# A change to a kernel

A Trainium2 kernel in Tile. Each change is traced through the code before it is run; then its result is given, and at the end why.

## The inputs

From the reference program:

~~~python
D_MODEL = 1024
BATCH = 1
SEQ = 256
DEPTH = 1
MIX_WIDTH = D_MODEL
SGU_GROUPS = 4
SGU_CH = D_MODEL // 8
SGU_WIDTH = SGU_GROUPS * SGU_CH
CHUNK = 128
DIFF_HEADS = 4
DIFF_QK_DIM = D_MODEL // 16
DIFF_V_DIM = 2 * DIFF_QK_DIM
DIFF_QK_WIDTH = DIFF_HEADS * 2 * DIFF_QK_DIM
DIFF_WIDTH = DIFF_HEADS * DIFF_V_DIM
Q_BLOCK = 128
IN_WIDTH = 2 * SGU_WIDTH + 2 * DIFF_QK_WIDTH + DIFF_WIDTH
MEM_LEN = 256
MEM_HEADS = 4
MEM_HEAD_DIM = D_MODEL // MEM_HEADS
MEM_WIDTH = MEM_HEADS * MEM_HEAD_DIM
N_GROUPS = 4
EXPERTS_PER_GROUP = 8
N_EXPERTS = N_GROUPS * EXPERTS_PER_GROUP
TOP_K = 2
D_EXPERT = D_MODEL // 2
EXPERT_BLOCK = 128
RMS_EPS = 1e-6
LN_EPS = 1e-5
N_MIXERS = 2
ATT_HEADS = 8
ATT_HEAD_DIM = D_MODEL // ATT_HEADS
MOBA_BLOCK = 256
MOBA_TOPK = 3
MOBA_QUERY_CHUNK = 32
MLSTM_HEADS = 8
MLSTM_DV = D_MODEL // MLSTM_HEADS
MLSTM_DQK = MLSTM_DV // 2
MLSTM_CHUNK = 64
GATE_SOFTCAP = 15.0
D_FF = 4 * D_MODEL
N_ATTN_LAYERS = (DEPTH + N_MIXERS - 1) // N_MIXERS
def setup_inputs(seed=0):
    out = dict(first_inputs(seed))
    for name, value in second_inputs(seed + 1).items():
        if name != "x":
            out[name + "_2"] = value
    return out
def setup_inputs(seed=0):
    import zlib
    import numpy as np
    out = dict(_drawn_inputs(seed))
    spreads = {}
    factors = {'sgu_ln_b': 3.914,
     'lambda_k1': 4.558,
     'lambda_q2': 4.616,
     'norm_xq': 2.844,
     'norm_mem': 3.618,
     'b_router_group': 50.016,
     'b_router_expert': 30.916,
     'norm_ffn': 3.055}
    for name, (base, spread) in spreads.items():
        noise = np.random.default_rng([zlib.crc32(name.encode()), seed]).standard_normal(out[name].shape)
        drawn = base * np.exp(spread * noise) if base else spread * noise
        out[name] = __import__('jax').numpy.asarray(drawn.astype(out[name].dtype))
    for name, factor in factors.items():
        out[name] = (out[name] * factor).astype(out[name].dtype)
    return out
~~~

## The kernel

This version passes the check below. Parts that the changes do not touch are left out, as marked.

~~~python
from contextlib import ExitStack
import concourse.bass as bass
import concourse.tile as tile
from concourse import mybir
from concourse._compat import with_exitstack
from concourse.bass import ds
F32 = mybir.dt.float32
F32R = mybir.dt.float32r
BF = mybir.dt.bfloat16
I32 = mybir.dt.int32
U32 = mybir.dt.uint32
AF = mybir.ActivationFunctionType
OP = mybir.AluOpType
AX = mybir.AxisListType
NEG = -1.0e30
RMS_EPS = 1e-6
LN_EPS = 1e-5
MAGIC = float(0x5F3759DF)
LAMBDA_INIT = 0.8 - 0.6
CAP = 64
NE = 32
STRIDE = 256
RAW = 6
RAW2 = 2
SPL = 6
POOLQ = (1,)
LEAD, S0, S1, S2, S3 = 5, 2, 3, 3, 4
UNITS = (0, 1, 4, 5, 6, 7, 2, 3)
class K:
    def __init__(self, tc, I, out):
        self.tc = tc
        self.nc = tc.nc
        self.I = I
        self.out = out
        self.raw2 = None
        self.turn = 0
    def raw_tile(self):
        t = self.turn % (RAW + RAW2)
        self.turn += 1
        pool = self.raw if self.raw2 is None or t < RAW else self.raw2
        return pool.tile([128, 2048], F32, name="raw")
# ... lines 42 to 44 left out
def rsqrt(k, v, n, scale=None):
    nc = k.nc
    seed = small(k, n, "rqi", dt=I32)
    nc.vector.tensor_scalar(seed, v.bitcast(I32), -0.5, MAGIC, op0=OP.mult, op1=OP.add)
    r0 = seed.bitcast(F32)
    y, w, u = small(k, n, "rqy"), small(k, n, "rqw"), small(k, n, "rqu")
    r = small(k, n, "rqr", 6)
    if n == 1:
        nc.vector.scalar_tensor_tensor(y, r0, v, r0, op0=OP.mult, op1=OP.mult)
        nc.vector.tensor_scalar(w, y, -1.0, None, op0=OP.add)
        nc.vector.tensor_scalar(u, y, C4, C3 - C4, op0=OP.mult, op1=OP.add)
        t = small(k, 1, "rqt")
        nc.vector.tensor_scalar(t, u, w, C2, op0=OP.mult, op1=OP.add)
        rw = small(k, 1, "rqx")
        if scale is not None:
            rs = small(k, 1, "rqs")
            nc.vector.tensor_mul(rs, r0, scale)
            r0 = rs
        nc.vector.tensor_mul(rw, r0, w)
        t2 = small(k, 1, "rqt")
        nc.vector.tensor_scalar(t2, t, w, C1, op0=OP.mult, op1=OP.add)
        nc.vector.tensor_scalar(r, t2, rw, r0, op0=OP.mult, op1=OP.add)
        return r
    nc.vector.tensor_mul(y, r0, r0)
    nc.vector.tensor_mul(y, y, v)
    nc.vector.tensor_scalar(w, y, -1.0, None, op0=OP.add)
    nc.vector.tensor_scalar(u, w, C4, C3, op0=OP.mult, op1=OP.add)
    nc.vector.tensor_mul(u, u, w)
    nc.vector.scalar_tensor_tensor(u, u, C2, w, op0=OP.add, op1=OP.mult)
    nc.vector.scalar_tensor_tensor(u, u, C1, w, op0=OP.add, op1=OP.mult)
    nc.vector.scalar_tensor_tensor(r, u, 1.0, r0, op0=OP.add, op1=OP.mult)
    return r
class Chunk:
# ... lines 78 to 103 stand in the diff
        hi, lo = self.parts[u // 2]
        s = slice((u % 2) * 512, (u % 2) * 512 + 512)
        return hi[:, s], lo[:, s]
def cols(w, c0):
    return w[:, c0:c0 + 512].rearrange("(kt p) n -> p kt n", p=128)
def rows(w, r0):
    return w[r0:r0 + 512, :].rearrange("(ft p) n -> p ft n", p=128)
def tok(tb):
    return slice(tb * 128, tb * 128 + 128)
def half(n):
    return slice(n * 512, n * 512 + 512)
def mm3(nc, out, lhs, rhs, start, stop):
    (lh, ll), (rh, rl) = lhs, rhs
    nc.tensor.matmul(out, lh, rh, start=start, stop=False, skip_group_check=True)
    nc.tensor.matmul(out, lh, rl, start=False, stop=False, skip_group_check=True)
    nc.tensor.matmul(out, ll, rh, start=False, stop=stop, skip_group_check=True)
def token_major(k, xT, chunk, in_turn=False):
    xh, xl = xT
    ps = [k.acc.tile([128, 512], F32, name="acc") for _ in range(2)]
    order = [(kt, tb) for kt in UNITS for tb in range(2)]
    if in_turn:
        order.sort(key=lambda o: o[1])
    for kt, tb in order:
        t = tok(tb)
        mm3(k.nc, ps[tb], (xh[:, kt, t], xl[:, kt, t]), chunk.unit(kt), kt == UNITS[0], kt == UNITS[-1])
    return ps
def feature_major(k, xT, chunk, pool):
    xh, xl = xT
    for pair in range(2):
        ps = pool.tile([128, 2, 256], F32, name="acc" if pool is k.acc else "wk")
        for r in range(2):
            f = tok(2 * pair + r)
            for kt in UNITS:
                wh, wl = chunk.unit(kt)
                mm3(k.nc, ps[:, r], (wh[:, f], wl[:, f]), (xh[:, kt], xl[:, kt]),
                    kt == UNITS[0], kt == UNITS[-1])
        yield pair, ps
def load_gain(k, name):
    gb = k.pa.tile([128, 1024], F32, name="gb", bufs=2)
    src = k.I[name]
    k.nc.gpsimd.dma_start(gb, bcast_rows(src, 1024))
    return gb
def small(k, n, name, bufs=4, dt=F32):
    return k.sm.tile([128, n], dt, name=name if n <= 2 else name + "8", bufs=bufs if n <= 2 else 2)
def mean_sq(k, src, junk=None):
    m = small(k, 1, "ms", 8)
    if junk is None:
        junk = k.wk.tile([128, 512], F32, name="wk")
    k.nc.scalar.activation(junk, src, AF.Square, scale=1.0 / 32, accum_out=m)
    return m
def rms(k, parts):
    v = small(k, 1, "rv")
    if len(parts) == 1:
        k.nc.vector.tensor_scalar(v, parts[0], RMS_EPS, None, op0=OP.add)
    else:
        k.nc.vector.tensor_scalar(v, parts[0], parts[1], RMS_EPS, op0=OP.add, op1=OP.add)
    return rsqrt(k, v, 1)
def diagonal(k, r):
    diag = k.pa.tile([128, 128], F32, name="diag", bufs=2)
    k.nc.vector.tensor_scalar(diag, k.ident, r, None, op0=OP.mult)
    return diag
def split_T(k, y, xT, tb, r=None, halves=(0, 1)):
    nc = k.nc
    xh, xl = xT
    diag = k.ident if r is None else diagonal(k, r)
    for q in halves:
        ps = k.wk.tile([128, 4, 128], F32, name="wk")
        for j in range(4):
            nc.tensor.matmul(ps[:, j], y[:, tok(4 * q + j)], diag, start=True, stop=True)
        d = (slice(None), slice(4 * q, 4 * q + 4), tok(tb))
        nc.scalar.activation(xh[d], ps, AF.Copy)
        nc.vector.tensor_sub(xl[d], ps, xh[d].bitcast(F32))
def new_T(k):
    xh = k.pa.tile([128, 8, 256], F32R, name="hTh", bufs=2)
    xl = k.pa.tile([128, 8, 256], F32R, name="hTl", bufs=2)
    return xh, xl
def project_add(k, xT, w, gb, perm=False):
    nc, x = k.nc, k.x
    y = k.pa.tile([128, 2, 1024], F32, name="big8", bufs=1)
    parts = [[], []]
    for n in range(2):
        c = Chunk(k, cols(w, n * 512))
        for tb, ps in enumerate(token_major(k, xT, c, in_turn=(n == 1))):
            xs = x[:, tb, half(n)]
            nc.vector.tensor_add(xs, xs, ps)
            parts[tb].append(mean_sq(k, xs))
            gs = gb[:, half(n)]
            ys = y[:, tb, half(n)]
            if perm:
                ys = y[:, tb].rearrange("t (kt p) -> t p kt", kt=8)[:, n * 64:n * 64 + 64]
                xs, gs = (v.rearrange("t (p kt) -> t p kt", kt=8) for v in (xs, gs))
            nc.vector.tensor_mul(ys, xs, gs)
    return y, parts
def setup(k, const):
    nc, I = k.nc, k.I
    x = const.tile([128, 2, 1024], F32, name="x")
    for tb in range(2):
        nc.sync.dma_start(x[:, tb], I["x"][0, tok(tb), :])
    k.x = x
    ident = const.tile([128, 128], F32, name="ident")
    nc.gpsimd.memset(ident, 1.0)
    nc.gpsimd.affine_select(ident, ident, pattern=[[-1, 128]], compare_op=OP.is_equal, fill=0.0,
                            base=0, channel_multiplier=1)
    k.ident = ident
    di = k.pa.tile([128, 384], I32, name="gb", bufs=2)
# ... lines 209 to 216 left out
def softmax_parts(k, s, n, p):
    nc = k.nc
    nm = small(k, n, "nm")
    nc.vector.tensor_reduce(nm, s, axis=AX.X, op=OP.max, negate=True)
    sm = small(k, n, "sme")
    for i in range(n):
        nc.scalar.activation(p[:, i], s[:, i], AF.Exp, bias=nm[:, i:i + 1],
                             accum_out=sm[:, i:i + 1])
# ... lines 225 to 227 left out
def first_mixers(k):
    nc, tc, I = k.nc, k.tc, k.I
    x = k.x
    with ExitStack() as ctx:
# ... lines 232 to 237 left out
        hT = new_T(k)
        y = k.pa.tile([128, 2, 1024], F32, name="big8", bufs=1)
        gmix = k.pa.tile([128, 1024], F32, name="gb", bufs=2)
        nc.sync.dma_start(gmix, bcast_rows(I["norm_mix"], 1024))
        for tb in range(2):
            parts = [mean_sq(k, x[:, tb, half(n)]) for n in range(2)]
# ... lines 244 to 247 left out
        for tb, ps in enumerate(token_major(k, hT, c)):
# ... lines 249 to 251 left out
        for j, ps in feature_major(k, hT, c, k.acc):
            nc.scalar.activation(qT[:, 2 * j:2 * j + 2], ps, AF.Copy, scale=64 ** -0.5)
        gmem = k.pa.tile([128, 1024], F32, name="gb", bufs=2)
        nc.sync.dma_start(gmem, bcast_rows(I["norm_mem"], 1024))
        mem = k.pa.tile([128, 2, 1024], F32, name="big8", bufs=1)
# ... lines 257 to 272 left out
        for j, ps in feature_major(k, hT, c, k.acc):
# ... lines 274 to 277 left out
        nc.vector.tensor_reduce(ls, lt, axis=AX.X, op=OP.add)
# ... lines 279 to 285 left out
        for tb in range(2):
            parts = [mean_sq(k, mem[:, tb, half(n)]) for n in range(2)]
# ... lines 288 to 296 left out
                sp = k.wk.tile([128, 384], F32, name="wk")
# ... lines 298 to 309 left out
        po = []
        def diff_values(h):
            if not po:
                po.extend(k.acc.tile([128, 4, 128], F32, name="acc") for _ in range(2))
            p = S[h][:, 0]
            pt = k.wk.tile([128, 384], F32, name="wk")
# ... lines 316 to 326 left out
        for tb, ps in enumerate(token_major(k, hT, c)):
# ... lines 328 to 341 left out
        for tb in range(2):
# ... lines 343 to 347 left out
        for j, ps in feature_major(k, hT, c, k.acc):
# ... lines 349 to 362 left out
        for j, _ in enumerate(mem_k(0)):
# ... lines 364 to 377 left out
        pw = k.wk.tile([128, 512], F32, name="wk")
# ... lines 379 to 382 left out
        for tb in range(2):
            t = tok(tb)
            sp = k.wk.tile([128, 4, 128], F32, name="wk")
# ... lines 386 to 392 left out
        for _ in mem_k(1):
            pass
        for qb in range(2):
            o = os[qb]
            nc.vector.tensor_mul(o, o, ro[:, qb * 4:qb * 4 + 4, None].to_broadcast([128, 4, 128]))
            pt = k.wk.tile([128, 4, 128], F32, name="wk")
            for h in range(4):
                nc.tensor.transpose(pt[:, h], o[:, h], k.ident)
            t = tok(qb)
            nc.scalar.activation(mh[:, 4:8, t], pt, AF.Copy, scale=subln)
            nc.vector.scalar_tensor_tensor(ml[:, 4:8, t], pt, subln, mh[:, 4:8, t].bitcast(F32),
                                           op0=OP.mult, op1=OP.subtract)
        def mem_v(n):
            c = Chunk(k, cols(wkv, 1024 + n * 512))
            t = a4([128, 2, 512])
            vm.append(t)
            for tb, ps in enumerate(token_major(k, mT, c)):
                nc.scalar.activation(t[:, tb], ps, AF.Copy)
        def mem_q(n, hq):
            c = Chunk(k, cols(I["w_q_mem"][0], n * 512))
            t = a4([128, 4, 256])
            qm.append(t)
            for j, ps in feature_major(k, hq, c, k.acc):
                nc.scalar.activation(t[:, 2 * j:2 * j + 2], ps, AF.Copy, scale=256 ** -0.5)
        y, parts = project_add(k, (mh, ml), I["w_out"][0], gxq)
        hq = new_T(k)
        for tb in range(2):
            split_T(k, y[:, tb], hq, tb, rms(k, parts[tb]))
# ... lines 421 to 423 left out
        def scores(h):
            for qb in range(2):
                sp = k.wk.tile([128, 1, 256], F32, name="wk")
                for d in range(2):
                    f = 2 * h + d
                    nc.tensor.matmul(sp[:, 0], qm[f // 4][:, f % 4, tok(qb)], kmT[f // 4][:, f % 4],
# ... lines 430 to 434 left out
        oT = []
        def attend(h):
            if not oT:
                oT.extend(new_T(k))
            oh, ol = oT
            pT = t2([128, 2, 256])
            for qb in range(2):
                pt = k.wk.tile([128, 2, 128], F32, name="wk")
                for mb in range(2):
                    nc.tensor.transpose(pt[:, mb], PR[h, qb][:, 0, tok(mb)], k.ident)
                nc.scalar.activation(pT[:, :, tok(qb)], pt, AF.Copy)
            po = k.wk.tile([128, 2, 256], F32, name="wk")
            for d in range(2):
                f = 2 * h + d
                for mb in range(2):
                    nc.tensor.matmul(po[:, d], vm[f // 4][:, mb, tok(f % 4)], pT[:, mb],
                                     start=(mb == 0), stop=(mb == 1))
            nc.scalar.activation(oh[:, 2 * h:2 * h + 2], po, AF.Copy)
            nc.vector.tensor_sub(ol[:, 2 * h:2 * h + 2], po, oh[:, 2 * h:2 * h + 2].bitcast(F32))
        scores(0)
        scores(1)
        attend(0)
        attend(1)
        mem_q(1, hq)
        scores(2)
        scores(3)
        mem_v(1)
        attend(2)
        attend(3)
    return tuple(oT)
def route_tables(k, R):
    nc, I = k.nc, k.I
    mp = rp = R.mp
    ii = rp.tile([128, 2, 64], I32, name="ii")
# ... lines 469 to 475 stand in the diff
    ri = rp.tile([128, NE], I32, name="ri")
    nc.gpsimd.iota(ri[0:64], pattern=[[STRIDE, NE]], base=0, channel_multiplier=1)
    nc.gpsimd.iota(ri[64:128], pattern=[[STRIDE, NE]], base=0, channel_multiplier=1)
    R.rowid = rowid = mp.tile([128, NE], F32, name="rowid")
    nc.vector.tensor_copy(rowid, ri)
    gi = rp.tile([128, 16], I32, name="gi")
    nc.gpsimd.iota(gi, pattern=[[2 * STRIDE, 16]], base=0, channel_multiplier=0)
    gbase = rp.tile([128, 16], F32, name="gbase")
    nc.vector.tensor_copy(gbase, gi)
    R.fold = fold = mp.tile([128, 64], F32, name="fold")
    nc.vector.tensor_copy(fold[0:64], k.ident[0:64, 0:64])
    nc.vector.tensor_copy(fold[64:128], k.ident[64:128, 64:128])
    tri = rp.tile([128, 128], BF, name="tri")
    nc.gpsimd.memset(tri, 1.0)
    nc.gpsimd.affine_select(tri, tri, pattern=[[1, 128]], compare_op=OP.is_gt, fill=0.0,
                            base=0, channel_multiplier=-1)
# ... lines 492 to 607 stand in the diff
                                           op0=OP.mult, op1=OP.add)
        ovs = rp.tile([128, 1], F32, name="ovs")
        nc.vector.tensor_reduce(ovs, ov, axis=AX.XY, op=OP.add)
        pf = k.wk.tile([1, 128], F32, name="wk")
        nc.tensor.transpose(pf, ovs, k.ident)
# ... lines 613 to 619 stand in the diff
    nc, tc, I = k.nc, k.tc, k.I
    x = k.x
    wg, wu, wd = I["w_gate"][0], I["w_up"][0], I["w_down"][0]
    R = Routing()
    with ExitStack() as ctx:
        R.mp = mp = ctx.enter_context(tc.tile_pool(name="moe", bufs=1))
        R.rp = mp
        R.P = mp.tile([128, 2, 256], F32, name="P")
        R.sidm = mp.tile([128, 2, 2, 16], F32, name="sidm")
        R.wc = mp.tile([128, NE], F32, name="wc")
        R.wov = mp.tile([128, 2, NE], F32, name="wov")
        R.flag = mp.tile([1, 1], I32, name="flag")
        k.raw2 = R.raw2 = ctx.enter_context(tc.tile_pool(name="raw2", bufs=RAW2))
# ... lines 633 to 640 stand in the diff
            else:
                src = wd[e].rearrange("(p ft) n -> p ft n", p=128)
            return Chunk(k, src, split=False)
# ... lines 644 to 658 stand in the diff
            for tb in range(2):
                s0, s1 = (R.sidm[:, tb, i, g:g + 1] if g else R.sid[:, tb, i:i + 1] for i in range(2))
                d0 = mp.tile([128, 128], F32, name="d0", bufs=2)
                if g == 0:
                    nc.vector.tensor_scalar(d0, R.iof, s0, None, op0=OP.is_equal)
                    nc.vector.scalar_tensor_tensor(D[:, tb], R.iof, s1, d0, op0=OP.is_equal, op1=OP.add)
                else:
                    d1 = mp.tile([128, 128], F32, name="d1", bufs=1)
                    nc.gpsimd.tensor_scalar(d0, R.iof, s0, None, op0=OP.is_equal)
                    nc.gpsimd.tensor_scalar(d1, R.iof, s1, None, op0=OP.is_equal)
                    nc.gpsimd.tensor_tensor(D[:, tb], d0, d1, op=OP.add)
            xg = k.pa.tile([128, 2, 8, 2, 64], F32R, name="hTh", bufs=2)
            XG[g] = xg, D
        def gather(g, q):
            xg, D = XG[g]
            ps = k.wk.tile([128, 4, 128], F32, name="wk")
            for j in range(4):
                for tb in range(2):
                    nc.tensor.matmul(ps[:, j], R.h[:, tb, tok(4 * q + j)], D[:, tb],
                                     start=(tb == 0), stop=(tb == 1))
            src = ps.rearrange("p kt (e s) -> p e kt s", e=2)
            hi, lo = (xg[:, :, 4 * q:4 * q + 4, i] for i in range(2))
            nc.scalar.activation(hi, src, AF.Copy)
            nc.vector.tensor_sub(lo, src, hi.bitcast(F32))
        def gu(e, chunk):
            ps = k.wk.tile([128, 512], F32, name="wk")
            xg = XG[e // 2][0]
            for kt in UNITS:
                st = xg[:, e % 2, kt].rearrange("p h s -> p (h s)")
                for i, w in enumerate(chunk.unit(kt)):
# ... lines 689 to 698 stand in the diff
                    for i, y in enumerate((yh, yl)):
                        nc.tensor.matmul(macc[tb][n], dt[:, tok(tb)], y[:, half(n)], start=False,
                                         stop=(e == NE - 1 and i == 1), skip_group_check=True)
        gsb = {}
        def gate(e):
            ps = gu(e, chunks.pop((e, 0)))
# ... lines 705 to 721 stand in the diff
                split(S0)
                u = mp.tile([128, 512], F32, name="usb", bufs=2)
                nc.vector.tensor_copy(u, ps)
                if pend is not None:
                    scatter(*pend)
                split(S1)
                pt = k.wk.tile([128, 2, 4, 64], F32, name="wk")
                for i, t in enumerate((gsb[e], u)):
                    for f in range(4):
                        nc.tensor.matmul(pt[:, i, f], t[:, f:512:4], R.fold, start=True, stop=True)
                sg = mp.tile([128, 4, 64], F32, name="sg", bufs=2)
                nc.scalar.activation(sg, pt[:, 0], AF.Silu)
                a = mp.tile([128, 4, 64], F32, name="a", bufs=2)
                nc.vector.tensor_mul(a, sg, pt[:, 1])
                ahl = mp.tile([128, 4, 2, 64], F32R, name="ahl", bufs=2)
                nc.vector.tensor_copy(ahl[:, :, 0], a)
                nc.vector.tensor_sub(ahl[:, :, 1], a, ahl[:, :, 0].bitcast(F32))
                g = e // 2 + 1
                if g < NE // 2:
                    gather(g, e % 2)
# ... lines 742 to 747 stand in the diff
                for u in UNITS:
                    f, n = divmod(u, 2)
                    st = ahl[:, f].rearrange("p a b -> p (a b)")
                    for i, w in enumerate(c.unit(u)):
                        nc.tensor.matmul(py[n], st, w, start=(u < 2 and i == 0),
                                         stop=(u in UNITS[-2:] and i == 1), skip_group_check=True)
                t0 = mp.tile([128, 2, 256], F32, name="t0", bufs=1)
                nc.gpsimd.tensor_scalar(t0, R.P, R.rowid[:, e:e + 1], None, op0=OP.is_equal)
                dt = mp.tile([128, 256], F32R, name="dt", bufs=2)
                nc.gpsimd.tensor_tensor(dt, t0[:, 0], t0[:, 1], op=OP.add)
                if e % 2 == 1 and g + 1 < NE // 2:
                    one_hots(g + 1)
                split(12 - S0 - S1 - S2 - S3)
                y8 = k.pa.tile([128, 2, 1024], F32R, name="hTl", bufs=2)
                yh, yl = y8[:, 0], y8[:, 1]
                for n in range(2):
                    s = half(n)
                    nc.scalar.activation(yh[:, s], py[n], AF.Copy, scale=R.wc[:, e:e + 1])
                    nc.vector.scalar_tensor_tensor(yl[:, s], py[n], R.wc[:, e:e + 1], yh[:, s].bitcast(F32),
                                                   op0=OP.mult, op1=OP.subtract)
                pend = (e, dt, yh, yl)
                if e == 0:
                    gf = load_gain(k, "norm_final")
                    g1 = load_gain(k, "norm_mix_pre_2")
                    nc.gpsimd.tensor_tensor(g1, g1, gf, op=OP.mult)
        scatter(*pend)
        k.raw2 = None
        wq = I["attn_w_qkv_2"][0]
        ahead = [Chunk(k, cols(wq, c0), split=(c0 == 0)) for c0 in (0, 1024, 2048)]
        spill(k, R, macc)
    return macc, gf, g1, ahead
def spill(k, R, macc):
    nc, tc, I = k.nc, k.tc, k.I
    n_over = nc.values_load(R.flag[0:1, 0:1], min_val=0, max_val=512)
    with tc.If(n_over > 0):
        hT = k.pa.tile([128, 8, 256], F32, name="hTl", bufs=2)
        for kt in range(8):
            ps = k.wk.tile([128, 256], F32, name="wk")
            for tb in range(2):
                nc.tensor.transpose(ps[:, tok(tb)], R.h[:, tb, tok(kt)], k.ident)
            nc.scalar.activation(hT[:, kt], ps, AF.Copy)
        with tc.For_i(0, NE, 1) as e:
            def half_load(name, j):
                w = R.raw2.tile([128, 2048], F32, name="raw")
                src = I[name][0][ds(e, 1)].rearrange("o (p a) n -> p (o a) n", p=128)
# ... lines 793 to 795 left out
            pg = [[k.wk.tile([128, 512], F32, name="wk") for _ in range(2)] for _ in range(2)]
            for i, name in enumerate(("w_gate", "w_up")):
                for j in range(2):
                    w = half_load(name, j)
                    for kt in range(4):
                        for tb in range(2):
                            nc.tensor.matmul(pg[tb][i], hT[:, 4 * j + kt, tok(tb)], w[:, half(kt)],
                                             start=(j == 0 and kt == 0), stop=(j == 1 and kt == 3))
            aT = []
            for tb in range(2):
                a = R.mp.tile([128, 512], F32, name="gsb", bufs=2)
                nc.scalar.activation(a, pg[tb][0], AF.Silu)
                nc.vector.tensor_mul(a, a, pg[tb][1])
                pt = k.wk.tile([128, 4, 128], F32, name="wk")
                for f in range(4):
                    nc.tensor.transpose(pt[:, f], a[:, f:512:4], k.ident)
                t = R.mp.tile([128, 4, 128], F32, name="usb", bufs=2)
                nc.scalar.activation(t, pt, AF.Copy)
                aT.append(t)
            py = [[k.wk.tile([128, 512], F32, name="wk") for _ in range(2)] for _ in range(2)]
# ... lines 816 to 843 left out
def second(k, macc, gf, gG, ahead):
    nc, tc, I = k.nc, k.tc, k.I
    x = k.x
    with ExitStack() as ctx:
        p3 = ctx.enter_context(tc.tile_pool(name="p3", bufs=1))
        def a4(shape, dt=F32):
            return p3.tile(shape, dt, name="a4", bufs=6)
        ones = p3.tile([128, 128], F32, name="ones")
        nc.gpsimd.memset(ones, 1.0)
        hT = new_T(k)
        y = k.pa.tile([128, 2, 1024], F32, name="big8", bufs=1)
        vs = p3.tile([128, 4], F32, name="vs")
        for tb in range(2):
# ... lines 857 to 860 left out
        for tb in range(2):
            px, py = [], []
            for n in range(2):
                xs, ys = x[:, tb, half(n)], y[:, tb, half(n)]
# ... lines 865 to 873 left out
        rb = p3.tile([128, 256], F32, name="rb")
        pr = k.wk.tile([128, 256], F32, name="wk")
        for tb in range(2):
            nc.tensor.matmul(pr[:, tok(tb)], ones, diagonal(k, r4[:, 2 + tb:3 + tb]), start=True, stop=True)
        nc.vector.tensor_copy(rb, pr)
        for tb in range(2):
# ... lines 880 to 883 left out
        oh, ol = new_T(k)
# ... lines 885 to 887 left out
        for hf in range(2):
# ... lines 889 to 900 left out
            for hh in range(4):
                h = 4 * hf + hh
                sp = k.wk.tile([128, 384], F32, name="wk")
# ... lines 904 to 907 left out
                pt = k.wk.tile([128, 384], F32, name="wk")
# ... lines 909 to 917 left out
                po = k.wk.tile([128, 256], F32, name="wk")
# ... lines 919 to 926 left out
        for tb in range(2):
            nc.gpsimd.tensor_tensor(xg[tb], x[:, tb], g2, op=OP.mult)
        nc.gpsimd.tensor_tensor(gmg, gm, g2, op=OP.mult)
        acc = [[], []]
        ug = k.pa.tile([128, 2, 1024], F32, name="big8", bufs=1)
        z = [a4([128, 1024]) for _ in range(2)]
        parts = [[], []]
# ... lines 934 to 939 left out
        hT = new_T(k)
        s2 = []
        for tb in range(2):
# ... lines 943 to 961 left out
        acc = [[k.acc.tile([128, 512], F32, name="acc") for _ in range(2)] for _ in range(2)]
# ... lines 963 to 974 left out
        def down(j, a):
            ah, al = a
            c = Chunk(k, rows(wd, j * 512))
            order = [(tb, u // 2, u % 2) for u in UNITS for tb in range(2)]
# ... lines 979 to 989 left out
        ug = k.pa.tile([128, 2, 1024], F32, name="big8", bufs=1)
        for tb in range(2):
# ... lines 992 to 994 left out
def model(ctx: ExitStack, tc: tile.TileContext, I, out):
    k = K(tc, I, out)
    const = ctx.enter_context(tc.tile_pool(name="const", bufs=1))
    k.sm = ctx.enter_context(tc.tile_pool(name="small", bufs=1))
    k.raw = ctx.enter_context(tc.tile_pool(name="rawp", bufs=RAW))
    k.whi = ctx.enter_context(tc.tile_pool(name="whip", bufs=SPL))
    k.wlo = ctx.enter_context(tc.tile_pool(name="wlop", bufs=SPL))
    k.pa = ctx.enter_context(tc.tile_pool(name="pa", bufs=1))
    k.acc = ctx.enter_context(tc.tile_pool(name="accp", bufs=4, space=bass.MemoryType.PSUM))
    k.wk = ctx.enter_context(tc.tile_pool(name="wkp", bufs=4, space=bass.MemoryType.PSUM))
    setup(k, const)
    oT = first_mixers(k)
# ... lines 1007 to 1031 left out
~~~

## The check

Each version is built for the chip and then run in the instruction-level simulator with its race detector on. The run must end, and the outputs must be finite and agree with the reference within bounds. A version can fail by a data race, a semaphore race, a deadlock, NaN or inf, wrong values, a read of memory that it has not written, or a refusal by the build. The simulator fills memory that was never written with NaN and refuses most reads of bytes that still belong to an earlier tile. Tile gives a tile its slot at its first write; tiles of one tag take their slots in the order in which the code first writes them, while other ready work may be reordered; a deadlock over slots is found when the kernel is built.

## Change 1, to the kernel above

~~~diff
--- before.py
+++ after.py
@@ -78,26 +78,29 @@
     def __init__(self, k, src, split=True):
         self.k = k
         a, n = src.shape[1:]
-        self.raw, self.parts = [], []
+        self.raw, self.his, self.parts = [], [], []
         for h in range(2):
             raw = k.raw_tile()
             k.nc.sync.dma_start(raw.rearrange("p (a n) -> p a n", n=n), src[:, h * a // 2:(h + 1) * a // 2])
             self.raw.append(raw)
         if split:
             self.split()
-    def split_one(self):
-        k, nc = self.k, self.k.nc
-        i = len(self.parts)
-        r = self.raw[i // 2][:, (i % 2) * 1024:(i % 2) * 1024 + 1024]
-        hi = k.whi.tile([128, 1024], F32R, name="whi")
-        nc.scalar.activation(hi, r, AF.Copy)
+    def quarter(self, i):
+        return self.raw[i // 2][:, (i % 2) * 1024:(i % 2) * 1024 + 1024]
+    def high(self):
+        hi = self.k.whi.tile([128, 1024], F32R, name="whi")
+        self.k.nc.scalar.activation(hi, self.quarter(len(self.his)), AF.Copy)
+        self.his.append(hi)
+        return len(self.his) == 4
+    def low(self):
+        k, i = self.k, len(self.parts)
         lo = k.wlo.tile([128, 1024], F32R, name="wlo")
-        eng = nc.gpsimd if i in POOLQ else nc.vector
-        eng.tensor_tensor(lo, r, hi.bitcast(F32), op=OP.subtract)
-        self.parts.append((hi, lo))
+        eng = k.nc.gpsimd if i in POOLQ else k.nc.vector
+        eng.tensor_tensor(lo, self.quarter(i), self.his[i].bitcast(F32), op=OP.subtract)
+        self.parts.append((self.his[i], lo))
         return i == 3
     def split(self):
-        while not self.split_one():
+        while not (self.high(), self.low())[1]:
             pass
         return self
     def unit(self, u):
@@ -469,7 +472,7 @@
     nc.gpsimd.iota(ii, pattern=[[STRIDE, 2], [1, 64]], base=0, channel_multiplier=0)
     R.iof = iof = mp.tile([128, 128], F32, name="iof")
     nc.vector.tensor_copy(iof, ii.rearrange("p a b -> p (a b)"))
-    im = rp.tile([128, 2, 64], I32, name="im")
+    im = rp.tile([128, 2, 64], I32, name="ii")
     nc.gpsimd.iota(im, pattern=[[0, 2], [1, 64]], base=0, channel_multiplier=0)
     imod = rp.tile([128, 128], F32, name="imod")
     nc.vector.tensor_copy(imod, im.rearrange("p a b -> p (a b)"))
@@ -492,116 +495,142 @@
     ones = rp.tile([128, 128], BF, name="ones")
     nc.gpsimd.memset(ones, 1.0)
     wr = rp.tile([128, 8, 36], F32, name="wr")
-    nc.gpsimd.dma_start(wr[:, :, 0:4], I["w_router_group"][0].rearrange("(p kt) n -> p kt n", p=128))
-    nc.gpsimd.dma_start(wr[:, :, 4:36], I["w_router_expert"][0].rearrange("(p kt) n -> p kt n", p=128))
+    nc.gpsimd.dma_start(wr[:, :, 0:4], I["w_router_group"][0].rearrange("(kt p) n -> p kt n", p=128))
+    nc.gpsimd.dma_start(wr[:, :, 4:36], I["w_router_expert"][0].rearrange("(kt p) n -> p kt n", p=128))
+    gc = rp.tile([128, 8], F32, name="gc")
+    nc.gpsimd.dma_start(gc, I["norm_ffn"].rearrange("o (kt p) -> p (o kt)", p=128))
+    nc.vector.tensor_mul(wr, wr, gc[:, :, None].to_broadcast([128, 8, 36]))
     rb = rp.tile([128, 36], F32, name="rb")
     nc.gpsimd.dma_start(rb[:, 0:4], bcast_rows(I["b_router_group"], 4))
     nc.gpsimd.dma_start(rb[:, 4:36], bcast_rows(I["b_router_expert"], 32))
     R.tables = imod, gbase, tri, ones, wr, rb
-def route(k, R, y, parts):
-    nc, x = k.nc, k.x
-    mp = rp = R.mp
-    imod, gbase, tri, ones, wr, rb = R.tables
-    hT = k.pa.tile([128, 8, 256], F32, name="hTl", bufs=2)
-    gp = rp.tile([128, 2, 8], F32, name="gp")
-    nc.vector.memset(gp, NEG)
-    lg = rp.tile([128, 2, NE], F32, name="lg")
-    g8 = rp.tile([128, 2, 8], F32, name="g8")
-    gi8 = rp.tile([128, 2, 8], U32, name="gi8")
-    g1 = rp.tile([128, 2, 4], F32, name="g1")
-    ep = rp.tile([128, 2, 4, 8], F32, name="ep")
-    el = rp.tile([128, 2, 8], F32, name="el")
-    e8 = rp.tile([128, 2, 8], F32, name="e8")
-    ei = rp.tile([128, 2, 8], U32, name="ei")
-    eid = rp.tile([128, 2, 2], F32, name="eid")
-    oh = rp.tile([128, 2, 2, NE], F32, name="oh")
-    M = rp.tile([128, 2, NE], BF, name="M")
-    op = rp.tile([128, 4, NE], F32, name="op")
-    pos = rp.tile([128, 2, 2], F32, name="pos")
-    R.sid = sid = rp.tile([128, 2, 2], F32, name="sid")
-    lp = k.wk.tile([128, 2, 36], F32, name="wk")
-    for tb in range(2):
-        for q in range(2):
-            ps = k.wk.tile([128, 4, 128], F32, name="wk")
-            for j in range(4):
-                nc.tensor.transpose(ps[:, j], y[:, tb, tok(4 * q + j)], k.ident)
-            if q:
-                nc.scalar.activation(hT[:, 4 * q:4 * q + 4, tok(tb)], ps, AF.Copy)
-            else:
-                nc.vector.tensor_copy(hT[:, 4 * q:4 * q + 4, tok(tb)], ps)
-        r = rms(k, parts[tb])
+class Router:
+    def __init__(self, k, R):
+        self.k, self.R = k, R
+        rp = R.mp
+        self.hT = k.pa.tile([128, 8, 256], F32, name="hTl", bufs=2)
+        self.gp = rp.tile([128, 2, 8], F32, name="gp")
+        k.nc.vector.memset(self.gp, NEG)
+        self.lg = rp.tile([128, 2, NE], F32, name="lg")
+        self.g8 = rp.tile([128, 2, 8], F32, name="g8")
+        self.gi8 = rp.tile([128, 2, 8], U32, name="gi8")
+        self.e8 = rp.tile([128, 2, 8], F32, name="e8")
+        self.oh = rp.tile([128, 2, 2, NE], F32, name="oh")
+        self.pos = rp.tile([128, 2, 2], F32, name="pos")
+        self.lp = [k.wk.tile([128, 2, 36], F32, name="wk")]
+    def transposed(self, tb, n, copy):
+        nc = self.k.nc
+        ps = self.k.wk.tile([128, 4, 128], F32, name="wk")
+        for j in range(4):
+            nc.tensor.transpose(ps[:, j], self.k.x[:, tb, tok(4 * n + j)], self.k.ident)
+        out = self.hT[:, 4 * n:4 * n + 4, tok(tb)]
+        if copy is nc.scalar:
+            copy.activation(out, ps, AF.Copy)
+        else:
+            copy.tensor_copy(out, ps)
+    def logits(self, tb):
+        wr = self.R.tables[4]
         for kt in range(8):
-            nc.tensor.matmul(lp[:, tb], hT[:, kt, tok(tb)], wr[:, kt], start=(kt == 0), stop=(kt == 7))
+            self.k.nc.tensor.matmul(self.lp[0][:, tb], self.hT[:, kt, tok(tb)], wr[:, kt],
+                                    start=(kt == 0), stop=(kt == 7))
+    def groups(self, tb, r):
+        nc, lp, rb, gp = self.k.nc, self.lp[0], self.R.tables[5], self.gp
         nc.vector.scalar_tensor_tensor(gp[:, tb, 0:4], lp[:, tb, 0:4], r, rb[:, 0:4],
                                        op0=OP.mult, op1=OP.add)
-        nc.vector.scalar_tensor_tensor(lg[:, tb], lp[:, tb, 4:36], r, rb[:, 4:36], op0=OP.mult, op1=OP.add)
-        nc.vector.max(g8[:, tb], gp[:, tb])
-        nc.vector.max_index(gi8[:, tb], g8[:, tb], gp[:, tb])
-        nc.scalar.activation(y[:, tb], y[:, tb], AF.Copy, scale=r)
-    R.h = y
-    gidx = gi8[:, :, 0:1]
-    nc.vector.tensor_tensor(g1, R.iof[:, None, 0:4].to_broadcast([128, 2, 4]),
-                            gidx.to_broadcast([128, 2, 4]), op=OP.is_equal)
-    nc.vector.tensor_mul(ep.rearrange("p t g e -> p (t g) e"), lg.rearrange("p t (g e) -> p (t g) e", g=4),
-                         g1.rearrange("p t g -> p (t g)")[:, :, None].to_broadcast([128, 8, 8]))
-    nc.vector.tensor_reduce(el, ep.rearrange("p t g e -> p t e g"), axis=AX.X, op=OP.add)
-    for tb in range(2):
-        nc.vector.max(e8[:, tb], el[:, tb])
-        nc.vector.max_index(ei[:, tb], e8[:, tb], el[:, tb])
-    nc.vector.scalar_tensor_tensor(eid, gidx.to_broadcast([128, 2, 2]), 8.0, ei[:, :, 0:2],
-                                   op0=OP.mult, op1=OP.add)
-    eid4 = eid.rearrange("p t k -> p (t k)")
-    nc.vector.tensor_tensor(oh.rearrange("p t k e -> p (t k) e"),
-                            R.iof[:, None, 0:NE].to_broadcast([128, 4, NE]),
-                            eid4[:, :, None].to_broadcast([128, 4, NE]), op=OP.is_equal)
-    nc.vector.tensor_add(M, oh[:, :, 0], oh[:, :, 1])
-    pp = k.wk.tile([128, 2, NE], F32, name="wk")
-    nc.tensor.matmul(pp[:, 0], tri, M[:, 0], start=True, stop=True)
-    nc.tensor.matmul(pp[:, 1], ones, M[:, 0], start=True, stop=False)
-    nc.tensor.matmul(pp[:, 1], tri, M[:, 1], start=False, stop=True)
-    for i in range(4):
-        tb, kk = divmod(i, 2)
-        nc.vector.scalar_tensor_tensor(op[:, i], oh[:, tb, kk], 1.0, pp[:, tb], op0=OP.mult,
-                                       op1=OP.mult, accum_out=pos[:, tb, kk:kk + 1])
-    nc.vector.scalar_tensor_tensor(sid, eid, float(STRIDE), pos, op0=OP.mult, op1=OP.add)
-    def weights():
-        for tb in range(2):
-            nc.vector.tensor_tensor(R.sidm[:, tb], sid[:, tb, :, None].to_broadcast([128, 2, 16]),
+        nc.vector.scalar_tensor_tensor(self.lg[:, tb], lp[:, tb, 4:36], r, rb[:, 4:36],
+                                       op0=OP.mult, op1=OP.add)
+        nc.vector.max(self.g8[:, tb], gp[:, tb])
+        nc.vector.max_index(self.gi8[:, tb], self.g8[:, tb], gp[:, tb])
+    def experts(self):
+        nc, R, rp, oh = self.k.nc, self.R, self.R.mp, self.oh
+        g1 = rp.tile([128, 2, 4], F32, name="g1")
+        ep = rp.tile([128, 2, 4, 8], F32, name="ep")
+        el = rp.tile([128, 2, 8], F32, name="el")
+        ei = rp.tile([128, 2, 8], U32, name="ei")
+        self.eid = eid = rp.tile([128, 2, 2], F32, name="eid")
+        gidx = self.gi8[:, :, 0:1]
+        nc.vector.tensor_tensor(g1, R.iof[:, None, 0:4].to_broadcast([128, 2, 4]),
+                                gidx.to_broadcast([128, 2, 4]), op=OP.is_equal)
+        nc.vector.tensor_mul(ep.rearrange("p t g e -> p (t g) e"),
+                             self.lg.rearrange("p t (g e) -> p (t g) e", g=4),
+                             g1.rearrange("p t g -> p (t g)")[:, :, None].to_broadcast([128, 8, 8]))
+        nc.vector.tensor_reduce(el, ep.rearrange("p t g e -> p t e g"), axis=AX.X, op=OP.add)
+        for tb in range(2):
+            nc.vector.max(self.e8[:, tb], el[:, tb])
+            nc.vector.max_index(ei[:, tb], self.e8[:, tb], el[:, tb])
+        nc.vector.scalar_tensor_tensor(eid, gidx.to_broadcast([128, 2, 2]), 8.0, ei[:, :, 0:2],
+                                       op0=OP.mult, op1=OP.add)
+        eid4 = eid.rearrange("p t k -> p (t k)")
+        nc.vector.tensor_tensor(oh.rearrange("p t k e -> p (t k) e"),
+                                R.iof[:, None, 0:NE].to_broadcast([128, 4, NE]),
+                                eid4[:, :, None].to_broadcast([128, 4, NE]), op=OP.is_equal)
+        self.M = M = rp.tile([128, 2, NE], BF, name="M")
+        nc.vector.tensor_add(M, oh[:, :, 0], oh[:, :, 1])
+    def counts(self):
+        nc, M = self.k.nc, self.M
+        tri, ones = self.R.tables[2:4]
+        self.pp = pp = self.k.wk.tile([128, 2, NE], F32, name="wk")
+        nc.tensor.matmul(pp[:, 0], tri, M[:, 0], start=True, stop=True)
+        nc.tensor.matmul(pp[:, 1], ones, M[:, 0], start=True, stop=False)
+        nc.tensor.matmul(pp[:, 1], tri, M[:, 1], start=False, stop=True)
+    def slots(self):
+        nc, R = self.k.nc, self.R
+        op = R.mp.tile([128, 4, NE], F32, name="op")
+        R.sid = R.mp.tile([128, 2, 2], F32, name="sid")
+        for i in range(4):
+            tb, kk = divmod(i, 2)
+            nc.vector.scalar_tensor_tensor(op[:, i], self.oh[:, tb, kk], 1.0, self.pp[:, tb], op0=OP.mult,
+                                           op1=OP.mult, accum_out=self.pos[:, tb, kk:kk + 1])
+        nc.vector.scalar_tensor_tensor(R.sid, self.eid, float(STRIDE), self.pos, op0=OP.mult, op1=OP.add)
+    def slots_by_group(self):
+        nc, R, gbase = self.k.nc, self.R, self.R.tables[1]
+        for tb in range(2):
+            nc.vector.tensor_tensor(R.sidm[:, tb], R.sid[:, tb, :, None].to_broadcast([128, 2, 16]),
                                     gbase[:, None, :].to_broadcast([128, 2, 16]), op=OP.subtract)
+    def exps(self):
+        nc, rp, gp, e8 = self.k.nc, self.R.mp, self.gp, self.e8
         gn = rp.tile([128, 2], F32, name="gn")
-        nc.vector.tensor_scalar(gn, g8[:, :, 0], -1.0, None, op0=OP.mult)
+        nc.vector.tensor_scalar(gn, self.g8[:, :, 0], -1.0, None, op0=OP.mult)
+        d = rp.tile([128, 2], F32, name="d")
+        nc.vector.tensor_sub(d, e8[:, :, 1], e8[:, :, 0])
         ge = rp.tile([128, 2, 4], F32, name="ge")
-        gs = rp.tile([128, 2], F32, name="gs")
+        self.gs = gs = rp.tile([128, 2], F32, name="gs")
         for tb in range(2):
             nc.scalar.activation(ge[:, tb], gp[:, tb, 0:4], AF.Exp, bias=gn[:, tb:tb + 1],
                                  accum_out=gs[:, tb:tb + 1])
-        d = rp.tile([128, 2], F32, name="d")
-        nc.vector.tensor_sub(d, e8[:, :, 1], e8[:, :, 0])
-        ed = rp.tile([128, 2], F32, name="ed")
-        nc.scalar.activation(ed, d, AF.Exp)
+        self.ed = rp.tile([128, 2], F32, name="ed")
+        nc.scalar.activation(self.ed, d, AF.Exp)
+    def weights(self):
+        k, nc, R, rp = self.k, self.k.nc, self.R, self.R.mp
+        imod = R.tables[0]
         den = rp.tile([128, 2], F32, name="den")
-        nc.vector.scalar_tensor_tensor(den, ed, 1.0, gs, op0=OP.add, op1=OP.mult)
-        w = rp.tile([128, 2, 2], F32, name="w")
+        nc.vector.scalar_tensor_tensor(den, self.ed, 1.0, self.gs, op0=OP.add, op1=OP.mult)
+        self.w = w = rp.tile([128, 2, 2], F32, name="w")
         nc.vector.reciprocal(w[:, :, 0], den)
-        nc.vector.tensor_mul(w[:, :, 1], w[:, :, 0], ed)
-        for kk in range(2):
-            ps = k.wk.tile([128, 256], F32, name="wk")
-            for tb in range(2):
-                nc.tensor.transpose(ps[:, tok(tb)], sid[:, tb, kk:kk + 1].to_broadcast([128, 128]), k.ident)
-            nc.vector.tensor_copy(R.P[:, kk], ps)
+        nc.vector.tensor_mul(w[:, :, 1], w[:, :, 0], self.ed)
         pw = k.wk.tile([128, NE], F32, name="wk")
         for i in range(4):
             tb, kk = divmod(i, 2)
             po = rp.tile([128, 128], F32, name="po", bufs=2)
-            nc.vector.tensor_scalar(po, imod, pos[:, tb, kk:kk + 1], None, op0=OP.is_equal)
+            nc.vector.tensor_scalar(po, imod, self.pos[:, tb, kk:kk + 1], None, op0=OP.is_equal)
             wf = rp.tile([128, NE], F32, name="wf", bufs=2)
-            nc.vector.tensor_scalar(wf, oh[:, tb, kk], w[:, tb, kk:kk + 1], None, op0=OP.mult)
+            nc.vector.tensor_scalar(wf, self.oh[:, tb, kk], w[:, tb, kk:kk + 1], None, op0=OP.mult)
             nc.tensor.matmul(pw, po, wf, start=(i == 0), stop=(i == 3))
         nc.vector.tensor_copy(R.wc, pw)
+    def rows(self):
+        k, nc, R = self.k, self.k.nc, self.R
+        ps = k.wk.tile([128, 2, 256], F32, name="wk")
+        for kk in range(2):
+            for tb in range(2):
+                nc.tensor.transpose(ps[:, kk, tok(tb)], R.sid[:, tb, kk:kk + 1].to_broadcast([128, 128]),
+                                    k.ident)
+        nc.vector.tensor_copy(R.P, ps)
+    def overflow(self):
+        k, nc, R, rp, oh = self.k, self.k.nc, self.R, self.R.mp, self.oh
         ov = rp.tile([128, 2, 2], F32, name="ov")
-        nc.vector.tensor_scalar(ov, pos, float(CAP), None, op0=OP.is_ge)
+        nc.vector.tensor_scalar(ov, self.pos, float(CAP), None, op0=OP.is_ge)
         wo = rp.tile([128, 2, 2], F32, name="wo")
-        nc.vector.tensor_mul(wo, w, ov)
+        nc.vector.tensor_mul(wo, self.w, ov)
         for tb in range(2):
             nc.vector.tensor_scalar(R.wov[:, tb], oh[:, tb, 0], wo[:, tb, 0:1], None, op0=OP.mult)
             nc.vector.scalar_tensor_tensor(R.wov[:, tb], oh[:, tb, 1], wo[:, tb, 1:2], R.wov[:, tb],
@@ -613,7 +642,6 @@
         ff = rp.tile([1, 1], F32, name="ff")
         nc.vector.tensor_reduce(ff, pf, axis=AX.X, op=OP.add)
         nc.vector.tensor_copy(R.flag, ff)
-    return weights
 class Routing:
     pass
 def moe(k, oT):
@@ -633,8 +661,14 @@
         k.turn = 0
         gain = load_gain(k, "norm_ffn")
         route_tables(k, R)
-        y, parts = project_add(k, oT, I["w_o_mem"][0], gain, perm=True)
-        weights = route(k, R, y, parts)
+        w_o = I["w_o_mem"][0]
+        parts = [[], []]
+        c = Chunk(k, cols(w_o, 0))
+        for tb, ps in enumerate(token_major(k, oT, c)):
+            xs = x[:, tb, 0:512]
+            nc.vector.tensor_add(xs, xs, ps)
+            parts[tb].append(mean_sq(k, xs, mp.tile([128, 512], F32, name="usb", bufs=2)))
+        last = Chunk(k, cols(w_o, 512))
         def load(e, kind):
             if kind < 2:
                 src = (wg, wu)[kind][e].rearrange("(p kt) n -> p kt n", p=128)
@@ -644,15 +678,27 @@
         order = [(0, 0)]
         for e in range(NE):
             order += [(e, 1)] + [(e + 1, 0)] * (e + 1 < NE) + [(e, 2)]
-        chunks, loaded = {}, []
+        chunks, loaded, lows = {}, [], []
+        def load_ahead():
+            while order and len(loaded) < (RAW + RAW2) // 2:
+                c = order.pop(0)
+                chunks[c] = load(*c)
+                loaded.append(chunks[c])
+        def his(n):
+            for _ in range(n):
+                load_ahead()
+                if loaded:
+                    lows.append(loaded[0])
+                    if loaded[0].high():
+                        loaded.pop(0)
+        def los(n):
+            for c in lows[:n]:
+                c.low()
+            del lows[:n]
         def split(n):
             for _ in range(n):
-                while order and len(loaded) < (RAW + RAW2) // 2:
-                    c = order.pop(0)
-                    chunks[c] = load(*c)
-                    loaded.append(chunks[c])
-                if loaded and loaded[0].split_one():
-                    loaded.pop(0)
+                his(1)
+                los(1)
         XG = {}
         def one_hots(g):
             D = mp.tile([128, 2, 128], F32, name="D", bufs=2)
@@ -689,10 +735,6 @@
                     nc.tensor.matmul(ps, st, w, start=(kt == UNITS[0] and i == 0),
                                      stop=(kt == UNITS[-1] and i == 1))
             return ps
-        one_hots(0)
-        gather(0, 0)
-        gather(0, 1)
-        macc = [[k.acc.tile([128, 512], F32, name="acc") for _ in range(2)] for _ in range(2)]
         def scatter(e, dt, yh, yl):
             for tb in range(2):
                 for n in range(2):
@@ -705,17 +747,69 @@
             g = mp.tile([128, 512], F32, name="gsb", bufs=2)
             nc.scalar.activation(g, ps, AF.Copy)
             gsb[e] = g
-        split(4)
-        gate(0)
-        weights()
-        for tb in range(2):
+        q = Router(k, R)
+        y = R.h = k.pa.tile([128, 2, 1024], F32, name="big8", bufs=1)
+        acc = [k.acc.tile([128, 512], F32, name="acc") for _ in range(2)]
+        def project(tb, units):
+            xh, xl = oT
+            for kt in units:
+                mm3(nc, acc[tb], (xh[:, kt, tok(tb)], xl[:, kt, tok(tb)]), last.unit(kt),
+                    kt == UNITS[0], kt == UNITS[-1])
+        def add(tb):
+            xs = x[:, tb, 512:1024]
+            nc.vector.tensor_add(xs, xs, acc[tb])
+            parts[tb].append(mean_sq(k, xs, mp.tile([128, 512], F32, name="usb", bufs=2)))
+            for n in range(2):
+                out = y[:, tb].rearrange("t (kt p) -> t p kt", kt=8)[:, n * 64:n * 64 + 64]
+                xs, gs = (v[:, half(n)].rearrange("t (p kt) -> t p kt", kt=8) for v in (x[:, tb], gain))
+                nc.gpsimd.tensor_tensor(out, xs, gs, op=OP.mult)
+        def init(tb):
             for n in range(2):
                 nc.tensor.matmul(macc[tb][n], k.ident, x[:, tb, half(n)], start=True, stop=False,
                                  skip_group_check=True)
-        one_hots(1)
-        split(LEAD)
+        order_of = {nc.tensor.engine, nc.scalar.engine, nc.vector.engine}
+        with tc.manual_schedule(engines=order_of):
+            project(0, UNITS)
+            q.transposed(0, 0, nc.scalar)
+            q.transposed(1, 0, nc.vector)
+            his(2)
+            add(0)
+            project(1, UNITS[:4])
+            q.transposed(0, 1, nc.scalar)
+            r0 = rms(k, parts[0])
+            nc.scalar.activation(y[:, 0], y[:, 0], AF.Copy, scale=r0)
+            los(2)
+            project(1, UNITS[4:])
+            q.logits(0)
+            add(1)
+            q.transposed(1, 1, nc.scalar)
+            r1 = rms(k, parts[1])
+            q.groups(0, r0)
+            his(1)
+            nc.scalar.activation(y[:, 1], y[:, 1], AF.Copy, scale=r1)
+            his(3)
+            q.logits(1)
+            macc = [[k.acc.tile([128, 512], F32, name="acc") for _ in range(2)] for _ in range(2)]
+            init(0)
+            q.groups(1, r1)
+            q.experts()
+            q.counts()
+            init(1)
+            q.slots()
+            one_hots(0)
+            los(2)
+            gather(0, 0)
+            q.exps()
+            q.slots_by_group()
+            los(1)
+            gather(0, 1)
+            one_hots(1)
+            los(1)
+            his(2)
+            gate(0)
+            his(1)
+            los(3)
         pend = None
-        order_of = {nc.tensor.engine, nc.scalar.engine, nc.vector.engine}
         with tc.manual_schedule(engines=order_of):
             for e in range(NE):
                 ps = gu(e, chunks.pop((e, 1)))
@@ -742,6 +836,11 @@
                 split(S2)
                 if e + 1 < NE:
                     gate(e + 1)
+                if e == 0:
+                    q.weights()
+                    q.rows()
+                if e == 1:
+                    q.overflow()
                 split(S3)
                 c = chunks.pop((e, 2))
                 py = [k.wk.tile([128, 512], F32, name="wk") for _ in range(2)]
~~~

### Trace

1. Hunks in order.
- `Chunk`: `split_one` becomes `high` (tag `whi`, scalar) and `low` (tag `wlo`, vector or gpsimd), with a list `his`.
- `route_tables`: `im` takes tag `ii`.
- `wr` is loaded as `(kt p)` and multiplied by a new `gc` of [128,8].
- `route` becomes `Router`, in pieces. It uses `hT` (tag `hTl`), `lp`, `pp`, `pw` and one [128,2,256] `ps` (tag `wk`).
- `moe`: `project_add` is unrolled and the mean-square scratch moves to `usb`. `split` is built from `his` and `los`.
- One-hots, gathers, `macc` and the residual init move into a first `manual_schedule`. `weights` and `rows` run at e=0, `overflow` at e=1.

2. Feature layout. Previously the router read the permuted `y`, where column kt*128+p holds feature 8p+kt, with `wr` as `(p kt)`. Now `transposed` reads `x[:, tb, tok(4 * n + j)]`, so partition p of tile kt is feature kt*128+p. `wr` as `(kt p)` matches this. The gain is missing from `x`, and `gc` as `o (kt p) -> p (o kt)` supplies gain[kt*128+p] by `tensor_mul(wr, wr, ...)`. Row scale r is applied in `groups`. The logits are equal up to fp32 rounding.

3. Is the `gc` DMA legal? The destination is [128,8], partition outermost. The source is 1024 single 4-byte elements. The Trainium skill says a non-contiguous last dim lowers to one descriptor per element, which is slow but likely valid here. At about 64 per engine it is far below any limit. The (1,1024) shape is suggested by DEPTH = 1 and the `[0]` on its neighbours; its declaration is not printed.

4. Does `R.h` still have the expert layout? `add` writes `y[:, tb].rearrange("t (kt p) -> t p kt", kt=8)[:, n * 64:n * 64 + 64]` from both halves of `x`. Half 0 is final from the first chunk, and half 1 is added just above. Then scalar scales `y[:, tb]` by r. `load` uses `(p kt)`, consistent. The multiply runs on gpsimd with SBUF operands only, and Tile orders the scalar read after it.

5. Accumulator banks, tag `acc`, 4 slots. `token_major` takes 2, `acc[0]` and `acc[1]` take 2, then `macc` needs 4. `init(0)` can use the first two. `init(1)` needs `acc[0]` and `acc[1]`, last read in `add(0)` and `add(1)`, both earlier in vector order. `macc` is bound before `init(0)` is called, so the closures resolve. Each init matmul is `start=True` in its own bank.

6. Tag `wk`, 4 slots. First writes: T(0,0), T(1,0), T(0,1), `lp`, T(1,1), `pp`, gather, gather, gate. `lp` lives from `logits(0)` to `groups(1, r1)`, leaving three slots. Its owning `Router` is built earlier, but the slot comes at first write. T(1,1) needs T(0,0)'s slot, freed by a scalar copy queued before. `logits(1)` with `start` clears bits of the shared bank, not data, as the Trainium skill's PSUM page states; `groups(0, r0)` reads `lp[:, 0]` first in any case.

7. Tags `hTl` and `hTh`, 2 slots each. `oT` holds one of each, while `mT`'s are free after `mem_v(1)`. Router `hT` takes the free `hTl`, and `xg(0)` the free `hTh`. `xg(1)`, in the loop, takes `oT`'s after `project(1, UNITS[4:])`. `y8` at e=0 takes the `ol` slot. All readers stand earlier.

8. Tag `whi`, 6 slots, per-engine order forced. The first w_o chunk uses 4, `last` uses 4, and after `token_major` only `last` is live. `his(2)` fills to 6. `his(1)` and `his(3)` need all four of `last`, whose final readers, `project(1, UNITS[4:])`, are already ahead on PE. Live: 6, namely (0,0) parts 0-3 and (0,1) parts 0-1.

9. Then `his(2)` stands before `gate(0)`, whose matmuls free (0,0). Is that a cycle? Scalar blocks at `his(2)` until PE reads those parts. PE needs the four lows of (0,0), which are `los(2)` and the next `los(2)`, both earlier. It also needs `xg(0)`, whose scalar copies in `gather` are earlier, and a `wk` slot, also freed earlier. Nothing in `gate(0)`'s matmuls comes after the blocked instruction on any forced engine. Scalar resumes, evacuates the gate, and runs `his(1)`. No cycle.

10. Counts: highs 2+1+3+2+1=9, lows 2+2+1+1+3=9, equal to the old 4+LEAD=9. `lows` is empty at the loop. Each entry is the chunk object, and `low` takes part `len(self.parts)`, whose high exists.

11. Raw tiles: `loaded.pop(0)` now occurs after the fourth high, before its low. The next `load_ahead` asks for (1,1) in slots still read by (0,0)'s lows 2 and 3. The DMA waits for those lows. They wait on nothing from that DMA, since (0,1), already loaded, feeds the next highs. The turn counter gives 4,5 | 6,7 | 0,1 | 2,3, so pools match.

12. Loop, e=0. Before `gate(1)`, 1+2+3+3=9 parts are outstanding over 6 slots. The last three wait for `gate(1)`, which needs only (1,0), low-split earlier. Then `weights`: `po` and `wf` have 2 buffers, so vector at i=2 waits for PE's i=0 matmul, behind `gate(1)`. Its lows are ahead, so it clears. `split(S3)` waits for `py` matmuls, which follow `pw` and `rows` on PE, fed by earlier vector work. It clears.

13. Reads of moved results. `R.P` and `R.wc` are written at e=0 before `t0` and the `yh` scaling. `R.sid` is written in `slots` before `one_hots(0)`. `R.sidm` is written in `slots_by_group` before `one_hots(1)`. `R.wov` and `R.flag` are written at e=1 and, outside `overflow`, read only in `spill`. `exps` follows `groups` and `experts`. The `tables` indices 0, 1, 2:4, 4, 5 agree with the tuple.

14. Middle trip e=15 and last e=31: `split` is the same pair of calls. Once `order` and `loaded` are empty, `his` appends nothing and `los` slices an empty list.

15. `ps` in `rows` is 2*256*4=2048 bytes, one bank. `im` sharing `ii` waits for the `iof` copy. Space shrinks by about 480 bytes. `usb` scratch is [128,512], the existing size. Whether omitted lines of `second` call `split_one` cannot be seen.

16. Weighing. The riskiest new access is the high split ahead of `gate(0)` into a full `whi` ring. It closes because both `los(2)` calls and the gathers precede it, so PE can drain (0,0). No wrong layout, unwritten read or cycle was found. The forecast is a pass, with residual risk in the builder's treatment of the element-wise `gc` load and of the first scheduled block.

Verdict before the run: it passes the check (chance of passing: 83 in 100).

### Result

The version passed the check.

## Why change 1 passed

A near version deadlocked:

~~~text
DeadlockException: Deadlock detected!
Tile gb_8111 (needed by I-8112, InstDMACopy from kernel.py::147) is waiting for a slot of tag 'gb' (without tag= or offset=, a tile's tag is its name) of pool 'pa' (bufs=2); all of that tag's slots are held by gb_2769, gb_2771.
Tile dt_3274 (needed by I-3275, InstTensorTensor from kernel.py::856) is waiting for a slot of tag 'dt' (without tag= or offset=, a tile's tag is its name) of pool 'moe' (bufs=2); all of that tag's slots are held by dt_2942, dt_3114.
[cut]
~~~

From that version to this one:

~~~diff
--- before.py
+++ after.py
@@ -840,7 +840,7 @@
                     q.weights()
                     q.rows()
-                split(S3)
                 if e == 1:
                     q.overflow()
+                split(S3)
                 c = chunks.pop((e, 2))
                 py = [k.wk.tile([128, 512], F32, name="wk") for _ in range(2)]
~~~

The easiest place to break is `q.overflow()` at e=1, and it holds because it stands before `split(S3)`. Inside `manual_schedule`, tensor, scalar and vector follow code order. After `gate(2)` the `whi` ring (SPL = 6) holds five live parts: four of (1,2) and one of the next chunk. `split(S3)` asks for four more highs, so three must wait for the `py` matmuls that read (1,2).

In the near version `overflow` came after `split(S3)`. Its vector work sat behind lows whose highs had no slot. Its transpose `nc.tensor.transpose(pf, ovs, k.ident)` sat ahead of the `py` matmuls and needed `ovs`. The highs wait for `py`, `py` waits for the transpose, and the transpose waits for vector. Here the vector work for `ovs` precedes the blocked lows, so the tensor queue reaches `py`.

The printed part of the message lists later waiters, not this cycle; the rest is cut. By id spacing `dt_2942` and `dt_3114` are likely those of e=1 and e=2. `dt_3274` would then wait for a `scatter` behind the stalled `py`, and `gb_8111` waits on `gb_2769` and `gb_2771`, likely `gf` and `g1`. The rule comes from the code's forced order and ring size. The build found the near version's deadlock, so no program reached a chip.

The trace in hindsight. The forecast was right. Step 12 came nearest: its recount holds, 1+2+3+3 = 9 parts over 6 slots at e=0, and it placed `split(S3)` behind the `py` matmuls after `pw` and `rows`. It did not carry this to e=1. Step 13 treated `overflow` only as a writer of `R.wov` and `R.flag`, and step 14 went to e=15, so the transpose of `ovs` and its place before `split(S3)` were never tested. Step 16 named the full ring before `gate(0)` as the main risk; its closure is sound, but the near run broke elsewhere. The pass settles the doubts on the `gc` load and the first scheduled block for this check. Step 15 left `second` open on left-out lines, and step 3 inferred the gain's shape.

To carry over. When work that feeds a tensor instruction is placed in a fixed-order block, count the live ring slots at that point on each trip where it runs. Check that its vector part does not stand behind a split that waits for matmuls later on the tensor queue.
